# A change to a kernel

A Trainium2 kernel in raw Bass. Each change is traced through the code before it is run; then its result is given, and at the end why.

## The inputs

From the reference program:

~~~python
D_MODEL = 1024
BATCH = 1
SEQ = 1024
DEPTH = 2
DEC_BATCH = 1
DEC_SEQ = 64
PAST_LEN = 1024
CHUNK = 64
D_MIX = D_MODEL
A_WIDTH = D_MIX // 2
A_BLOCKS = 8
A_BLOCK_W = A_WIDTH // A_BLOCKS
CONV_W = 4
LRU_C = 8.0
B_HEAD_DIM = 64
B_WIDTH = D_MIX // 4
B_HEADS = B_WIDTH // B_HEAD_DIM
IDX_HEADS = 8
IDX_DIM = 32
TOPK_MAX = 256
C_HALF = 32
C_HEAD_DIM = 2 * C_HALF
C_WIDTH = D_MIX // 4
C_HEADS = C_WIDTH // C_HEAD_DIM
Q_BLOCK = 128
EPS = 1e-6
IN_SIZES = (A_WIDTH, A_WIDTH, B_WIDTH, B_WIDTH, B_WIDTH, B_WIDTH, IDX_HEADS * IDX_DIM, IDX_DIM, IDX_HEADS,
            C_WIDTH, C_WIDTH, C_WIDTH, C_WIDTH)
D_IN = sum(IN_SIZES)
kernel_name = 'hybrid_rglru_dsa_diffattn_stream_step'
~~~

The reference program's inputs, by name, type and shape:

~~~text
x_prompt: float32 [1, 1024, 1024]
x_sample: float32 [1, 64, 1024]
cache_a_conv: float32 [2, 1, 3, 512]
state_a_h: float32 [2, 1, 512]
cache_b_k: float32 [2, 1, 1024, 4, 64]
cache_b_v: float32 [2, 1, 1024, 4, 64]
cache_b_kidx: float32 [2, 1, 1024, 32]
cache_c_k: float32 [2, 1, 1024, 4, 64]
cache_c_v: float32 [2, 1, 1024, 4, 64]
norm_pre: float32 [2, 1024]
norm_post: float32 [2, 1024]
w_in: float32 [2, 1024, 3368]
w_out: float32 [2, 1024, 1024]
a_conv_w: float32 [2, 4, 512]
a_conv_b: float32 [2, 512]
a_rg_w: float32 [2, 8, 64, 64]
a_rg_b: float32 [2, 512]
a_in_w: float32 [2, 8, 64, 64]
a_in_b: float32 [2, 512]
a_lambda: float32 [2, 512]
c_lam_q1: float32 [2, 32]
c_lam_k1: float32 [2, 32]
c_lam_q2: float32 [2, 32]
c_lam_k2: float32 [2, 32]
c_subln: float32 [2, 64]
~~~

## The kernel

This version passes the check below. Parts that the changes do not touch are left out, as marked.

~~~python
import concourse.bass as bass
from concourse import mybir
from contextlib import ExitStack
DEPTH = 2
P = 128
DM = 1024
KT = DM // P
NPR, NSA = 1024, 64
N = NPR + NSA
NT = 9
SAMPLE = NT - 1
PAST = 1024
AW = 512
AJ = AW // P
TAPS = 4
AXW = (TAPS - 1) + NPR + (TAPS - 1) + NSA
ACW = AXW - (TAPS - 1)
AS0 = NPR + TAPS - 1
HB, DB = 4, 64
HC, DC = 4, 64
CHALF = 32
HI, DI = 8, 32
TOPK = 256
EPS = 1e-6
LRU_C = 8.0
BW = 256
UW = 256
BANK = 512
LOWEST = -3.4028234663852886e38
MASKED = -1e30
UNITS = ["iq", "ik", "ax0", "ax1", "ag0", "ag1", "ck", "cq", "bk", "bq", "bv", "bg", "cv", "cg"]
RING = 2
C_CONVW, C_CONVB, C_RB, C_IB, C_LAM, C_BUF, C_H0 = 0, 16, 20, 24, 28, 32, 44
C_GPRE, C_INIT, C_LAMV, C_SUB = 48, 56, 58, 58 + 4 * CHALF
C_N = C_SUB + DC
def rows(t):
    return P if t < SAMPLE else NSA
def width(t):
    return P * (t + 1) if t < SAMPLE else PAST + NSA
def pieces(w):
    return [(c, min(BANK, w - c)) for c in range(0, w, BANK)]
def even_pieces(w):
    n = -(-w // BANK)
    assert w % (2 * n) == 0 or w == PAST + NSA
    return [(c, BANK * i, min(-(-w // n) + -(-w // n) % 2, w - c)) for i, c in
            enumerate(range(0, w, -(-w // n) + -(-w // n) % 2))]
SCORED = [t for t in range(NT) if width(t) > TOPK]
SC0, _at = {}, 0
for _t in SCORED:
    SC0[_t] = _at
    _at += width(_t)
SCW = _at
IXW = SCW // 2 + N
ORDER = [0, 1, 2, SAMPLE, 3, 4, 5, 6, 7]
BITS = 31
SPLITS = [8, 8, BITS - 16]
def schedule():
    units = [(t, kind, h) for t in ORDER for kind in "CB" for h in range(4)]
    steps = []
    per = 8
    waiting = []
    def qk(i):
        return [("qk", i, m) for m in range(2 if units[i][1] == "C" else 1)]
    steps += qk(0)
    for i, (t, kind, h) in enumerate(units):
        nk = -(-width(t) // P)
        groups = [("tr", i, g) for g in range(-(-nk // 4))]
        nxt = qk(i + 1) if i + 1 < len(units) else []
        if nxt:
            steps.append(nxt.pop(0))
        if i:
            steps.append(("pv", i - 1))
        while groups or nxt:
            if groups:
                steps.append(groups.pop(0))
            if nxt:
                steps.append(nxt.pop(0))
        if i % per == 1 and i >= per:
            steps.append(("ytr", i // per - 1))
            waiting.append(i // per - 1)
        if i > per * (ORDER.index(SAMPLE) + 1) + 2 and i % per in (3, 5, 7) and waiting:
            steps.append(("proj", waiting.pop(0)))
    steps.append(("pv", len(units) - 1))
    steps.append(("ytr", NT - 1))
    for n in waiting + [NT - 1]:
        steps.append(("proj", n))
    return units, steps
ATT, STEPS = schedule()
SLOTJOBS = [("xt", t) for t in range(NT)] + [("fm", "iq", 0), ("fm", "iq", 1), ("fm", "ik", 0), ("iwt",), ("iw",)]
for _t in SCORED:
    SLOTJOBS += [("iqs", _t, 0), ("iqs", _t, 1)] if _t == SCORED[0] else []
    for _h in range(HI):
        SLOTJOBS.append(("ix", _t, _h))
        if _h in (3, 5) and _t != SCORED[-1]:
            SLOTJOBS.append(("iqs", SCORED[SCORED.index(_t) + 1], _h // 4))
SLOTJOBS += [("fm", u, s) for u in UNITS[2:6] for s in range(2)]
SLOTJOBS += [("ga", j, g) for j in range(AJ) for g in range(2)]
SLOTJOBS += [("fm", u, s) for u in UNITS[6:10] for s in range(2)]
TMG = [(0, 4), (4, 8), (8, 9)]
SLOTJOBS += [("tm", u, g) for u in UNITS[10:] for g in range(len(TMG))]
SLOTJOBS += [s for s in STEPS if s[0] in ("qk", "proj")]
SLOT = {k: n for n, k in enumerate(SLOTJOBS)}
UNIT_END = {u: ("fm", u, 1) for u in UNITS[:10]} | {u: ("tm", u, 2) for u in UNITS[10:]} | {"ik": ("iwt",)}
MAPS = [s for s in STEPS if s[0] == "qk"]
TJOB = {k: n for n, k in enumerate([s for s in STEPS if s[0] in ("tr", "ytr")])}
def groups_of(i):
    return -(-(-(-width(ATT[i][0]) // P)) // 4)
def build(nc, x0, w_in, acst, gate_w, npost, w_out, ckT, kidxT, vcache,
          y, o_k, o_ik, o_v, o_conv, o_h):
    f32, bf16, i32, u16 = mybir.dt.float32, mybir.dt.bfloat16, mybir.dt.int32, mybir.dt.uint16
    ALU = mybir.AluOpType
    ACT = mybir.ActivationFunctionType
    X = mybir.AxisListType.X
    ctx = ExitStack()
    with ctx:
        f32r = mybir.dt.float32r
        room = [nc.sbuf_base]
        def region(name, cols):
            at = (room[0] + 31) // 32 * 32
            room[0] = at + 4 * cols
            return nc.alloc_sbuf_tensor_at(name, [P, cols], f32, offset=at), at
        def rounded(name, cols, at):
            return nc.alloc_sbuf_tensor_at(name, [P, cols], f32r, offset=at)
        def sb(name, cols, dt=f32):
            at = (room[0] + 31) // 32 * 32
            room[0] = at + cols * (2 if dt == bf16 else 4)
            return nc.alloc_sbuf_tensor_at(name, [P, cols], dt, offset=at)
# ... lines 128 to 135 left out
        r_res, at_res = region("r_res", DM)
        gpost = sb("gpost", DM)
# ... lines 138 to 151 left out
        wo = r_xn[:, 0:KT * DM].rearrange("p (k n) -> p k n", k=KT)
        qk = r_qk[:, :].rearrange("p (c n) -> p c n", c=8)
# ... lines 154 to 164 left out
        yTb = r_ax[:, 0:4 * N].rearrange("p (c n) -> p c n", c=4)
        ag = r_ag[:, :].rearrange("p (j n) -> p j n", j=AJ)
# ... lines 167 to 176 left out
        qpb = r_sc[:, 4 * N:4 * N + 4 * P].rearrange("p (h c n) -> p h c n", h=2, c=2)
        ixh = r_ix[:, :].bitcast(bf16)
        unsel = {t: ixh[:, SC0[t]:SC0[t] + width(t)] for t in SCORED}
        eqs = ixh[:, SCW:SCW + N]
        eqn = r_ix[:, :].bitcast(u16)[:, SCW + N:SCW + 2 * N]
        sc = {t: r_sc[:, SC0[t]:SC0[t] + width(t)] for t in SCORED}
        ex = [r_sc[:, b * N:(b + 1) * N] for b in range(4)]
        ring = [r_w[:, b * KT * UW:(b + 1) * KT * UW].rearrange("p (k n) -> p k n", k=KT) for b in range(RING)]
        pT = [r_w[:, b * NT * P:(b + 1) * NT * P].rearrange("p (k n) -> p k n", k=NT) for b in range(2)]
        yt = [r_w[:, 2 * NT * P + b * 512:2 * NT * P + (b + 1) * 512] for b in range(2)]
        ysq = r_w[:, 2 * NT * P + 1024:2 * NT * P + 1024 + DC]
        mixsq = r_w[:, :].bitcast(bf16)[:, 2 * (2 * NT * P + 1024 + DC):2 * (2 * NT * P + 1024 + DC) + DM]
        wg = r_res[:, :].rearrange("p (j g n) -> p j g n", j=AJ, g=2)
        res = r_res
        ssx, rsx = sm[:, 0:NT], sm[:, 16:16 + NT]
        iw = sm[:, 32:32 + NT * HI].rearrange("p (t h) -> p t h", t=NT)
        cnt, need = sm[:, 104:111], sm[:, 112:119]
        bitf = sm[:, 120:121]
        sp4, nsp8 = sm[:, 124:128], sm[:, 220:224]
        spt = sm[:, 128:144].rearrange("p (a j) -> p a j", a=4)
        lams = sm[:, 144:148]
        nlam = sm[:, 148:149]
        negm = sm[:, 152:156]
        den = sm[:, 156:160]
        rden = sm[:, 160:164]
        mixc = sm[:, 164:166]
        msc, rsc = sm[:, 168:172], sm[:, 172:176]
        sso, rso = sm[:, 176:178], sm[:, 178:180]
        hl = sm[:, 184:192].rearrange("p (j g) -> p j g", j=AJ)
        cvl = sm[:, 192:216].rearrange("p (j g c) -> p j g c", j=AJ, g=2)
        lamp = sm[:, 216:217]
        v, smask, cb, kb = smi[:, 0:7], smi[:, 7:14], smi[:, 14:21], smi[:, 21:28]
        bitv = smi[:, 28:29]
        lamjunk = sb("lamjunk", CHALF)
        sub2 = sb("sub2", DC)
        ps = ctx.enter_context(nc.psum_tensor("ps", [P, 8 * BANK], f32))
        slot_ap = [ps[:, 0:3 * BANK], ps[:, 3 * BANK:6 * BANK]]
        tbank = ps[:, 6 * BANK:7 * BANK]
        obank = ps[:, 7 * BANK:7 * BANK + DC]
        SEMS = []
        def sem(name):
            s = ctx.enter_context(nc.semaphore(name))
            SEMS.append(s)
            return s
        filled = [sem("filled_a"), sem("filled_b")]
        drained = [sem("drained_a"), sem("drained_b")]
        t_filled, t_drained = sem("t_filled"), sem("t_drained")
        o_filled, o_drained = sem("o_filled"), sem("o_drained")
        x_in = [sem("x_in0"), sem("x_in1")]
        cst_in, wg_zero, wg_in = sem("cst_in"), sem("wg_zero"), sem("wg_in")
        w_ready = [sem("w_ready0"), sem("w_ready1")]
        ikc_in = sem("ikc_in")
        ss_ready, rs_ready, xs_ready = sem("ss_ready"), sem("rs_ready"), sem("xs_ready")
        rl_used = sem("rl_used")
        pads = sem("pads")
        conv_done, cvl_done = sem("conv_done"), sem("cvl_done")
        sp_e, sp_ready = sem("sp_e"), sem("sp_ready")
        dve_step, pool_step = sem("dve_step"), sem("pool_step")
        tanh_ready, ez_ready, ez1_ready = sem("tanh_ready"), sem("ez_ready"), sem("ez1_ready")
        ikf_ready, high_ready, kc_high, kc_low = sem("ikf_ready"), sem("high_ready"), sem("kc_high"), sem("kc_low")
        qc_ready, qb_ready, qp_zero = sem("qc_ready"), sem("qb_ready"), sem("qp_zero")
# ... lines 238 to 250 left out
        setup = ctx.enter_context(nc.semaphore("setup"))
        copied = [ctx.enter_context(nc.semaphore("copied%d" % t)) for t in range(NT)]
        with nc.Block() as block:
            @block.sync
            def _(sp):
                for t in range(NT):
                    sp.dma_start(y[P * t:P * t + rows(t), :], x0[P * t:P * t + rows(t), :]).then_inc(copied[t], 16)
            @block.vector
            def _(dve):
                dve.wait_ge(setup, 4)
                idr = r_xn[:, 0:P]
                nc.vector.tensor_copy(idr, ident[:, :]).then_inc(setup, 1)
                dve.wait_ge(setup, 5)
                fold = r_xn[:, P:P + DI]
                nc.vector.tensor_tensor(fold, idr[:, 0:DI], idr[:, DI:2 * DI], ALU.add).then_inc(setup, 1)
                dve.wait_ge(setup, 6)
                nc.vector.tensor_tensor(fold, fold, idr[:, 2 * DI:3 * DI], ALU.add).then_inc(setup, 1)
                dve.wait_ge(setup, 7)
                nc.vector.tensor_tensor(fold, fold, idr[:, 3 * DI:4 * DI], ALU.add).then_inc(setup, 1)
                dve.wait_ge(setup, 8)
                for n, m in enumerate((selh, sell)):
                    nc.vector.memset(m[:, :].bitcast(f32), 0.0).then_inc(setup, 1)
                    dve.wait_ge(setup, 9 + 3 * n)
                    for g in (n, n + 2):
                        nc.vector.tensor_copy(m[:, DI * g:DI * (g + 1)], fold).then_inc(setup, 1)
            @block.gpsimd
            def _(pool):
                nc.gpsimd.memset(ident[:, :], 0.0).then_inc(setup, 1)
                nc.gpsimd.memset(diagm[:, :], 0.0).then_inc(setup, 1)
                nc.gpsimd.memset(mhalf[:, :], -0.5)
                nc.gpsimd.memset(chunk[:, :], 0.0).then_inc(setup, 1)
                pool.wait_ge(setup, 3)
                nc.gpsimd.memset(chunk[0:64, 64:128], 1.0)
                nc.gpsimd.affine_select(out=ident[:, :], in_=ident[:, :], compare_op=ALU.not_equal, fill=1.0,
                                        base=0, pattern=[[-1, P]], channel_multiplier=1).then_inc(setup, 1)
                nc.gpsimd.affine_select(out=diagm[:, :], in_=diagm[:, :], compare_op=ALU.not_equal, fill=MASKED,
                                        base=0, pattern=[[-1, P]], channel_multiplier=1)
        def on_slot(key, w=3 * BANK, r=P):
            return slot_ap[SLOT[key] % 2][0:r, 0:w]
        def wait_filled(eng, key):
            n = SLOT[key]
            eng.wait_ge(filled[n % 2], n // 2 + 1)
        def wait_drained(eng, key):
            n = SLOT[key]
            eng.wait_ge(drained[n % 2], n // 2 + 1)
        def drains(ins, key):
            return ins.then_inc(drained[SLOT[key] % 2], 1)
        def tokens_ready(eng):
            wait_drained(eng, ("tm", UNITS[-1], 1))
            wait_drained(eng, ("tm", UNITS[-1], 2))
        def sample_v(kt, kind, h):
            col = {"B": 0, "C": 2}[kind] * BW + DB * h
            if kt < PAST // P:
                return vc[:, kt, (0 if kind == "B" else BW) + DB * h:(0 if kind == "B" else BW) + DB * (h + 1)], P
            return vg[0:NSA, SAMPLE, col:col + DB], NSA
        def evac_pT(eng, copy, i, g):
            t = ATT[i][0]
            r, w = rows(t), width(t)
            eng.wait_ge(t_filled, TJOB[("tr", i, g)] + 1)
            if i >= 2 and g == 0:
                eng.wait_ge(o_filled, i - 1)
# ... lines 312 to 316 left out
            if w % P and k1 < 4 * g + 4 and k1 == w // P:
                ins = copy(pT[i % 2][0:w % P, k1, 0:r], src[0:w % P, k1 - k0, 0:r])
            ins.then_inc(t_drained, 1)
        def combine(dve, link, i, f):
            t, kind, h = ATT[i]
# ... lines 322 to 324 left out
            for m in range(maps):
                wait_drained(dve, ("qk", i, m))
            d = [den[0:r, (f + m) % 4:(f + m) % 4 + 1] for m in range(2)]
            rr = [rden[0:r, 2 * (i % 2) + m:2 * (i % 2) + m + 1] for m in range(2)]
# ... lines 329 to 337 left out
        def divide(dve, i, link):
            t, kind, h = ATT[i]
            n, r = i // 8, rows(t)
            vec = nc.vector
            dve.wait_ge(o_filled, i + 1)
            if n >= 2 and kind == "C" and h == 0:
                dve.wait_ge(t_filled, TJOB[("ytr", n - 2)] + 1)
            if kind == "C" and h == 0 and n >= 1:
                dve.wait_ge(y_ready, 2 * n - 1)
            col = (BW if kind == "C" else 0) + DC * h
            yy = yt[n % 2][0:r, col:col + DC]
            vec.tensor_scalar(yy, obank[0:r, :], rden[0:r, 2 * (i % 2):2 * (i % 2) + 1], None,
                              ALU.mult).then_inc(o_drained, 1)
            dve.wait_ge(o_drained, i + 1)
            if kind == "C":
                vec.scalar_tensor_tensor(ysq[0:r, :], yy, 1.0 / DC, yy, ALU.mult, ALU.mult,
                                         accum_out=msc[0:r, h:h + 1]).then_inc(yh_ready, 1)
        with nc.Fori(0, DEPTH) as layer:
            with nc.Block() as block:
                @block.sync
                def _(sp):
                    def load_x(t):
                        r0 = P * t
                        if t >= 2:
                            sp.wait_ge(xs_ready, t - 1)
                        sp.wait_ge(copied[t], 16)
                        sp.dma_start(xt[t % 2][0:rows(t), :], y[r0:r0 + rows(t), :]).then_inc(x_in[t % 2], 16)
                    def load_unit(u):
                        if u >= RING:
                            wait_filled(sp, UNIT_END[UNITS[u - RING]])
                        sp.dma_start(ring[u % RING], w_in[layer, u]).then_inc(w_ready[u % RING], 16)
# ... lines 369 to 378 left out
                    for half in range(2):
                        hp = slice(64 * half, 64 * half + 64)
                        sp.dma_start(wg[hp, :, :, 64 * half:64 * half + 64], gate_w[layer, half])\
                          .then_inc(wg_in, 16)
                    sp.dma_start(gpost[:, :], npost[layer]).then_inc(gpost_in, 16)
                    load_unit(2)
                    sp.wait_ge(ikf_ready, 1)
# ... lines 386 to 405 left out
                    def finish(n):
                        t = ORDER[n]
                        r, r0 = rows(t), P * t
                        if n >= 1:
                            sp.wait_ge(res_ready, n)
                        sp.dma_start(xres[0:r, :], y[r0:r0 + r, :]).then_inc(xres_in, 16)
                    def store(n):
                        t = ORDER[n]
                        r, r0 = rows(t), P * t
                        sp.wait_ge(res_ready, n + 1)
                        sp.dma_start(y[r0:r0 + r, :], res[0:r, :]).then_inc(y_stored, 16)
# ... lines 417 to 427 left out
                def _(pool):
                    steps = [0]
                    def link(ins):
                        steps[0] += 1
                        ins.then_inc(pool_step, 1)
                        pool.wait_ge(pool_step, steps[0])
                    nc.gpsimd.memset(r_res[:, :], 0.0).then_inc(wg_zero, 1)
                    for t in range(NT):
                        r = rows(t)
                        pool.wait_ge(ss_ready, t + 1)
                        link(nc.gpsimd.tensor_scalar(rsx[0:r, t:t + 1], ssx[0:r, t:t + 1], 1.0 / DM, EPS,
                                                     ALU.mult, ALU.add))
                        nc.gpsimd.tensor_tensor(rsx[0:r, t:t + 1], rsx[0:r, t:t + 1], mhalf[0:r, 0:1],
                                                ALU.pow).then_inc(rs_ready, 1)
                    pool.wait_ge(cst_in, 16)
                    link(nc.gpsimd.tensor_scalar(sub2[:, :], cst[:, C_SUB:C_SUB + DC],
                                                 cst[:, C_INIT + 1:C_INIT + 2], None, ALU.mult))
                    wait_drained(pool, ("fm", "ax1", 0))
                    wait_drained(pool, ("fm", "ax1", 1))
                    for j in range(AJ):
                        nc.gpsimd.tensor_copy(cvl[:, j, 0, :], ax[j][:, NPR:NPR + 3])
                        ins = nc.gpsimd.tensor_copy(cvl[:, j, 1, :], ax[j][:, AXW - 3:AXW])
                    ins.then_inc(cvl_done, 1)
                    for j in range(AJ):
                        wait_drained(pool, ("ga", j, 1))
                        nc.gpsimd.tensor_tensor(ac[j], ac[j], tw[2 * (j % 2) + 1], ALU.mult).then_inc(gx_done, 1)
                        q = ax[j][:, 0:ACW]
                        pool.wait_ge(tanh_ready, j + 1)
                        nc.gpsimd.tensor_scalar(q, q, 1.0, None, ALU.add).then_inc(ez1_ready, 1)
                        pool.wait_ge(ez1_ready, j + 1)
                        nc.gpsimd.tensor_tensor(q, q, tw[2 * (j % 2)], ALU.mult).then_inc(decay_done, 1)
                    pool.wait_ge(gx_done, AJ)
                    pool.wait_ge(root_ready, 1)
                    for j in range(AJ):
                        nc.gpsimd.tensor_tensor(ac[j], ac[j], tw[j], ALU.mult).then_inc(u_ready, 1)
                    for j in range(AJ):
                        pool.wait_ge(h_ready, 2 * j + 2)
                        if j == 0:
                            wait_drained(pool, ("fm", "ag1", 0))
                            wait_drained(pool, ("fm", "ag1", 1))
                        nc.gpsimd.tensor_tensor(ag[:, j, 0:NPR], ag[:, j, 0:NPR], tw[j][:, 0:NPR], ALU.mult)
                        nc.gpsimd.tensor_tensor(ag[:, j, NPR:N], ag[:, j, NPR:N], tw[j][:, AS0:ACW],
                                                ALU.mult).then_inc(ya_ready, 1)
                    pool.wait_ge(sel_ready, len(SCORED))
                    nc.gpsimd.memset(qpc, 0.0)
                    nc.gpsimd.memset(qpb, 0.0).then_inc(qp_zero, 1)
                    pool.wait_ge(qp_zero, 1)
                    for key in (("fm", "cq", 0), ("fm", "cq", 1), ("fm", "bq", 0), ("fm", "bq", 1)):
                        wait_drained(pool, key)
                    def pad_c(n):
                        t, r = ORDER[n], rows(ORDER[n])
                        if n:
                            wait_filled(pool, ("qk", 8 * n - 5, 1))
                        for g in range(4):
                            rg = slice(CHALF * g, CHALF * (g + 1))
                            ins = nc.gpsimd.tensor_copy(qpc[rg, g // 2, g % 2, :, 0:r],
                                                        qk[rg, QK0["cq"]:QK0["cq"] + 2, P * t:P * t + r])
                            if g < 3:
                                link(ins)
                        ins.then_inc(qc_ready, 1)
                        pool.wait_ge(qc_ready, n + 1)
                    def pad_b(n):
                        t, r = ORDER[n], rows(ORDER[n])
                        if n:
                            wait_filled(pool, ("qk", 8 * n - 1, 0))
                        for g in range(2):
                            rg = slice(DB * g, DB * (g + 1))
                            ins = nc.gpsimd.tensor_copy(qpb[rg, g, :, 0:r],
                                                        qk[rg, QK0["bq"]:QK0["bq"] + 2, P * t:P * t + r])
                            if g < 1:
                                link(ins)
                        ins.then_inc(qb_ready, 1)
                        pool.wait_ge(qb_ready, n + 1)
                    pad_c(0)
                    pad_b(0)
                    for s in STEPS:
# ... lines 504 to 508 left out
                        if s[0] == "pv":
# ... lines 510 to 513 left out
                            yy = yt[n % 2]
                            pool.wait_ge(o_drained, s[1] + 1)
                            if kind == "C":
                                pool.wait_ge(yh_ready, HC * (n + 1))
                                link(nc.gpsimd.tensor_scalar(rsc[0:r, :], msc[0:r, :], EPS, None, ALU.add))
                                link(nc.gpsimd.tensor_tensor(rsc[0:r, :], rsc[0:r, :], mhalf[0:r, :], ALU.pow))
                                c3 = yy[0:r, BW:2 * BW].rearrange("p (h d) -> p h d", h=HC)
                                g3 = vg[0:r, t, 3 * BW:4 * BW].rearrange("p (h d) -> p h d", h=HC)
                                if n == 0:
                                    tokens_ready(pool)
                                link(nc.gpsimd.tensor_tensor(
                                    c3, c3, rsc[0:r, :].unsqueeze(2).to_broadcast([r, HC, DC]), ALU.mult))
                                link(nc.gpsimd.tensor_tensor(
                                    c3, c3, sub2[0:r, :].unsqueeze(1).to_broadcast([r, HC, DC]), ALU.mult))
                                nc.gpsimd.tensor_tensor(c3, c3, g3, ALU.mult).then_inc(y_ready, 1)
                            else:
                                nc.gpsimd.tensor_tensor(yy[0:r, 0:BW], yy[0:r, 0:BW], vg[0:r, t, BW:2 * BW],
                                                        ALU.mult).then_inc(y_ready, 1)
                        elif s[0] == "proj":
                            n = s[1]
                            t = ORDER[n]
                            r = rows(t)
                            b = n % 2
                            pool.wait_ge(sso_ready, n + 1)
                            link(nc.gpsimd.tensor_scalar(rso[0:r, b:b + 1], sso[0:r, b:b + 1], 1.0 / DM, EPS,
                                                         ALU.mult, ALU.add))
                            nc.gpsimd.tensor_tensor(rso[0:r, b:b + 1], rso[0:r, b:b + 1], mhalf[0:r, 0:1],
                                                    ALU.pow).then_inc(rso_ready, 1)
                            wait_drained(pool, s)
                            pool.wait_ge(xres_in, 16 * (n + 1))
                            nc.gpsimd.tensor_tensor(res[0:r, :], res[0:r, :], xres[0:r, :], ALU.add)\
                              .then_inc(res_ready, 1)
                @block.scalar
                def _(act):
                    for t in range(NT):
                        r = rows(t)
                        act.wait_ge(x_in[t % 2], 16 * (t // 2 + 1))
                        if t:
                            act.wait_ge(ss_ready, t)
                        nc.scalar.activation(xsq[0:r, :], xt[t % 2][0:r, :], ACT.Square,
                                             accum_out=ssx[0:r, t:t + 1]).then_inc(ss_ready, 1)
# ... lines 555 to 594 left out
                    def stack_out(t, half):
                        key = ("iqs", t, half)
                        r = rows(t)
                        wait_filled(act, key)
                        if t in SCORED[2:] and half == 0:
                            wait_filled(act, ("ix", SCORED[SCORED.index(t) - 2], HI - 1))
                        src = on_slot(key).rearrange("p (g n) -> p g n", g=3)[:, 0:2, 0:2 * r]\
                            .rearrange("p g (c n) -> p g c n", c=2)
                        drains(nc.scalar.activation(iqs4[SCORED.index(t) % 2][:, 2 * half:2 * half + 2, :, 0:r], src,
                                                    ACT.Copy), key)
# ... lines 605 to 632 left out
                    for j in range(AJ):
                        b = 2 * (j % 2)
                        for g, dst in enumerate((tw[b], tw[b + 1])):
                            key = ("ga", j, g)
                            if j >= 2:
                                act.wait_ge(decay_done if g == 0 else gx_done, j - 1)
                            wait_filled(act, key)
                            bias = cst[:, (C_RB, C_IB)[g] + j:(C_RB, C_IB)[g] + j + 1]
# ... lines 641 to 658 left out
                    for u in UNITS[10:]:
                        for g, (t0, t1) in enumerate(TMG):
# ... lines 661 to 669 left out
                            drains(nc.scalar.activation(vg[0:r, t0:t1, c:c + BW], src, fn), key)
                    act.wait_ge(sel_ready, len(SCORED))
                    nmap = 0
                    for s in STEPS:
                        if s[0] == "qk":
# ... lines 675 to 679 left out
                            if i >= 2:
                                last = TJOB[("tr", i - 2, groups_of(i - 2) - 1)]
                                act.wait_ge(t_filled, last + 1)
                            ins = nc.scalar.activation(ex[2 * (i % 2) + m][0:r, 0:w], on_slot(s, w, r), ACT.Exp,
                                                       bias=negm[0:r, c:c + 1], accum_out=den[0:r, c:c + 1])
                            drains(ins, s)
                            nmap += 1
                        elif s[0] == "tr" and ATT[s[1]][1] == "C":
                            i, g = s[1], s[2]
                            evac_pT(act, nc.scalar.copy, i, g)
                        elif s[0] == "ytr":
                            n = s[1]
                            t = ORDER[n]
                            r = rows(t)
                            act.wait_ge(t_filled, TJOB[s] + 1)
                            src = tbank.rearrange("p (c n) -> p c n", c=4)[:, :, 0:r]
                            nc.scalar.activation(yTb[:, :, P * t:P * t + r], src, ACT.Copy).then_inc(t_drained, 1)
                        elif s[0] == "proj":
                            n = s[1]
                            r = rows(ORDER[n])
                            wait_filled(act, s)
                            if n >= 1:
                                act.wait_ge(sso_ready, n)
                            if n >= 2:
                                act.wait_ge(rso_ready, n - 1)
                            nc.scalar.activation(mixsq[0:r, :], on_slot(s, DM, r), ACT.Square,
                                                 accum_out=sso[0:r, n % 2:n % 2 + 1]).then_inc(sso_ready, 1)
                @block.vector
                def _(dve):
                    steps = [0]
                    def link(ins):
                        steps[0] += 1
                        ins.then_inc(dve_step, 1)
                        dve.wait_ge(dve_step, steps[0])
                    vec = nc.vector
                    dve.wait_ge(cst_in, 16)
                    for q in range(2):
                        a = cst[:, C_LAMV + 2 * q * CHALF:C_LAMV + (2 * q + 1) * CHALF]
# ... lines 718 to 723 left out
                    def scale_x(t):
                        r = rows(t)
                        dve.wait_ge(rs_ready, t + 1)
                        if t >= 2:
                            n = SLOT[("xt", t - 2)]
                            dve.wait_ge(filled[n % 2], n // 2 + 1)
                        vec.tensor_scalar(xs[t % 2][0:r, :], xt[t % 2][0:r, :], rsx[0:r, t:t + 1], None,
                                          ALU.mult).then_inc(xs_ready, 1)
# ... lines 732 to 797 left out
                    def count(bound, last_inc):
                        for c, t in enumerate(SCORED):
                            b = bound if isinstance(bound, float) else bound[0:rows(t), c:c + 1]
                            ins = vec.tensor_scalar(unsel[t][0:rows(t), :], sc[t][0:rows(t), :], b, None,
                                                    ALU.is_ge, ALU.add, accum_out=cnt[0:rows(t), c:c + 1])
                        return ins
# ... lines 804 to 810 left out
                    def search(rounds):
                        base = steps[0]
                        per = 4
                        with dve.Fori(0, rounds) as i:
                            vec.scalar_tensor_tensor(cb, v, bitv, smask, ALU.bitwise_or, ALU.bitwise_xor)\
                               .then_inc(dve_step, 1)
                            dve.wait_ge(dve_step, i * per + (base + 1))
                            count(cb.bitcast(f32), None).then_inc(dve_step, 1)
                            dve.wait_ge(dve_step, i * per + (base + 2))
                            vec.tensor_scalar(kb, cnt, float(TOPK), bitf, ALU.is_ge, ALU.mult).then_inc(dve_step, 1)
                            dve.wait_ge(dve_step, i * per + (base + 3))
                            vec.tensor_tensor(v, v, kb, ALU.bitwise_or)
                            vec.tensor_scalar(bitv, bitf, 0.5, None, ALU.mult)
                            vec.tensor_scalar(bitf, bitf, 0.5, None, ALU.mult).then_inc(dve_step, 1)
                            dve.wait_ge(dve_step, i * per + (base + 4))
                        steps[0] = base + per * rounds
                    search(SPLITS[0])
# ... lines 828 to 883 left out
                    for s in STEPS:
# ... lines 885 to 895 left out
                               .then_inc(negm_ready, 1)
                            nmap += 1
                        elif s[0] == "tr":
                            i, g = s[1], s[2]
                            if g == 0 and i == len(ATT) - 1:
                                combine(dve, link, i, first[i])
                            if ATT[i][1] == "B":
                                evac_pT(dve, vec.tensor_copy, i, g)
                            if g == 0 and i >= 1:
                                divide(dve, i - 1, link)
                        elif s[0] == "pv" and s[1] == len(ATT) - 1:
                            divide(dve, s[1], link)
                        elif s[0] == "proj":
                            n = s[1]
                            r = rows(ORDER[n])
                            dve.wait_ge(rso_ready, n + 1)
                            if n == 0:
                                dve.wait_ge(gpost_in, 16)
                            else:
                                dve.wait_ge(y_stored, 16 * n)
                            drains(vec.scalar_tensor_tensor(res[0:r, :], on_slot(s, DM, r), rso[0:r, n % 2:n % 2 + 1],
                                                            gpost[0:r, :], ALU.mult, ALU.mult), s)
                @block.tensor
                def _(pe):
                    def wait_free(key):
                        n = SLOT[key]
                        if n >= 2:
                            pe.wait_ge(drained[n % 2], n // 2)
                    def fills(ins, key):
                        ins.then_inc(filled[SLOT[key] % 2], 1)
                    for t in range(NT):
                        r = rows(t)
                        key = ("xt", t)
                        wait_free(key)
                        pe.wait_ge(xs_ready, t + 1)
                        for k in range(KT):
                            ins = nc.tensor.transpose(on_slot(key)[:, P * k:P * k + r], xs[t % 2][0:r, P * k:P * (k + 1)],
                                                      ident[0:r, 0:r])
                        fills(ins, key)
                    def unit_in(u):
                        n = UNITS.index(u)
                        pe.wait_ge(w_ready[n % RING], 16 * (n // RING + 1))
                        return ring[n % RING]
                    def channels(u, s):
                        key = ("fm", u, s)
                        w = unit_in(u)
                        wait_free(key)
                        for c0, cn in pieces(N):
                            for k in range(KT):
                                ins = nc.tensor.matmul(on_slot(key)[:, c0:c0 + cn], w[:, k, P * s:P * (s + 1)],
                                                       xnT[:, k, c0:c0 + cn], start=(k == 0), stop=(k == KT - 1))
                        fills(ins, key)
                    wait_drained(pe, ("xt", NT - 2))
                    wait_drained(pe, ("xt", NT - 1))
                    channels("iq", 0)
                    channels("iq", 1)
# ... lines 952 to 959 left out
                    wait_free(("iw",))
                    wait_drained(pe, ("iwt",))
                    for t in range(NT):
                        ins = nc.tensor.transpose(on_slot(("iw",))[0:rows(t), HI * t:HI * (t + 1)],
                                                  iwT[:, P * t:P * t + rows(t)], ident[0:HI, 0:HI])
                    fills(ins, ("iw",))
                    def stack(t, half):
                        key = ("iqs", t, half)
                        r = rows(t)
                        wait_free(key)
                        for g in (2 * half, 2 * half + 1):
                            rg = slice(DI * g, DI * (g + 1))
                            b0 = BANK * (g % 2)
                            for n, m in enumerate((selh, sell)):
                                ins = nc.tensor.matmul(on_slot(key)[:, b0:b0 + 2 * r], m[rg, :],
                                                       iq3[n][rg, :, P * t:P * t + r], start=(n == 0), stop=(n == 1))
                        fills(ins, key)
                    pe.wait_ge(setup, 14)
                    for key in (("fm", "iq", 0), ("fm", "iq", 1), ("fm", "ik", 0)):
                        wait_drained(pe, key)
                    pe.wait_ge(kc_low, 1)
                    for t in SCORED:
                        r, w = rows(t), width(t)
                        if t == SCORED[0]:
                            stack(t, 0)
                            stack(t, 1)
                        wait_drained(pe, ("iqs", t, 0))
                        wait_drained(pe, ("iqs", t, 1))
                        for h in range(HI):
                            key = ("ix", t, h)
# ... lines 990 to 1007 left out
                    for u in UNITS[2:6]:
                        channels(u, 0)
                        channels(u, 1)
                    pe.wait_ge(wg_in, 32)
                    for j in range(AJ):
                        pe.wait_ge(conv_done, j + 1)
# ... lines 1014 to 1037 left out
                    for s in STEPS:
                        if s[0] == "qk":
# ... lines 1040 to 1042 left out
                            if t == SAMPLE and not seen_sample:
                                pe.wait_ge(kc_in, 32)
                                seen_sample = True
                            wait_free(s)
# ... lines 1047 to 1050 left out
                            if h == 0 and m == 0:
                                pe.wait_ge(qc_ready if kind == "C" else qb_ready, i // 8 + 1)
                            cc = (2 if kind == "C" else 0) + h // 2
                            masked = unsel.get(t) if kind == "B" else None
                            if masked is not None:
                                pe.wait_ge(sel_ready, SCORED.index(t) + 1)
                            parts = pieces(w)
                            if t < SAMPLE and masked is None:
# ... lines 1059 to 1076 left out
                        elif s[0] == "tr":
# ... lines 1078 to 1081 left out
                            if n:
                                pe.wait_ge(t_drained, n)
                            if g == 0:
                                pe.wait_ge(comb_ready, i + 1)
                            for k in range(4 * g, min(4 * g + 4, -(-w // P))):
                                kn = min(P, w - P * k)
# ... lines 1088 to 1090 left out
                        elif s[0] == "pv":
                            i = s[1]
                            t, kind, h = ATT[i]
                            r, w = rows(t), width(t)
                            pe.wait_ge(t_drained, TJOB[("tr", i, groups_of(i) - 1)] + 1)
                            if i:
                                pe.wait_ge(o_drained, i)
                            nk = -(-w // P)
                            for k in range(nk):
# ... lines 1100 to 1105 left out
                                                       start=(k == 0), stop=(k == nk - 1))
                            ins.then_inc(o_filled, 1)
                        elif s[0] == "ytr":
                            n = s[1]
                            t = ORDER[n]
                            r = rows(t)
                            pe.wait_ge(t_drained, TJOB[s])
                            pe.wait_ge(y_ready, 2 * n + 2)
                            for c in range(4):
                                ins = nc.tensor.transpose(tbank[:, P * c:P * c + r],
                                                          yt[n % 2][0:r, P * c:P * (c + 1)], ident[0:r, 0:r])
                            ins.then_inc(t_filled, 1)
                        else:
                            n = s[1]
                            t = ORDER[n]
                            r = rows(t)
                            wait_free(s)
                            pe.wait_ge(t_drained, TJOB[("ytr", n)] + 1)
                            if n == 0:
                                pe.wait_ge(wo_in, 16)
                                pe.wait_ge(ya_ready, AJ)
                            for c0, cn in pieces(DM):
                                for k in range(KT):
                                    yk = ag[:, k, :] if k < AJ else yTb[:, k - AJ, :]
                                    ins = nc.tensor.matmul(on_slot(s)[0:r, c0:c0 + cn], yk[:, P * t:P * t + r],
                                                           wo[:, k, c0:c0 + cn], start=(k == 0), stop=(k == KT - 1))
                            fills(ins, s)
            nums = sorted(s.num for s in SEMS)
            nc.sync.sem_clear(range(nums[0], nums[-1] + 1))
            nc.all_engine_barrier()
def kernel(x_prompt, x_sample, cache_a_conv, state_a_h, cache_b_k, cache_b_v, cache_b_kidx, cache_c_k, cache_c_v,
           norm_pre, norm_post, w_in, w_out, a_conv_w, a_conv_b, a_rg_w, a_rg_b, a_in_w, a_in_b, a_lambda,
           c_lam_q1, c_lam_k1, c_lam_q2, c_lam_k2, c_subln):
    import math
    import numpy as np
    import concourse.bacc as bacc
    from concourse.bass_utils import run_bass_kernel_spmd
    L = DEPTH
    f = np.float32
# ... lines 1145 to 1151 left out
    def cols(name):
        a, n = col[name]
        return w[..., a:a + n]
# ... lines 1155 to 1162 left out
    def channels(a, n):
        return np.asarray(a).reshape(L, n, AJ, P).transpose(0, 3, 1, 2)
# ... lines 1165 to 1176 left out
    def heads_first(a):
        return np.asarray(a).reshape(L, PAST, 2, P).transpose(0, 3, 2, 1)
# ... lines 1179 to 1194 left out
    args = [nc.dram_tensor(n, a.shape, mybir.dt.float32, kind="ExternalInput").ap() for n, a in arrays.items()]
    args += [nc.dram_tensor(n, s, mybir.dt.float32, kind="ExternalOutput").ap() for n, s in outs.items()]
# ... lines 1197 to 1205 left out
    def group(g):
        s = slice(0, NPR) if g == 0 else slice(NPR, N)
        return [c(o_conv[g]), c(o_h[g]), c(o_k[0][:, None, s]), c(o_v[0][:, None, s]), c(o_ik[:, None, s]),
                c(o_k[1][:, None, s]), c(o_v[1][:, None, s])]
    return tuple([c(y[None, 0:NPR]), c(y[None, NPR:N])] + group(0) + group(1))
~~~

## The check

Each version is built for the chip and then run in the instruction-level simulator with its race detector on. The run must end, and the outputs must be finite and agree with the reference within bounds. A version can fail by a data race, a semaphore race, a deadlock, NaN or inf, wrong values, a read of memory that it has not written, or a refusal by the build. The simulator fills memory that was never written with NaN and refuses most reads of bytes that still belong to an earlier tile.

## Change 1, to the kernel above

~~~diff
--- before.py
+++ after.py
@@ -51,39 +51,52 @@
     _at += width(_t)
 SCW = _at
 IXW = SCW // 2 + N
-ORDER = [0, 1, 2, SAMPLE, 3, 4, 5, 6, 7]
+ORDER = [2, SAMPLE, 0, 1, 3, 4, 5, 6, 7]
 BITS = 31
 SPLITS = [8, 8, BITS - 16]
+FIRST_PROJ = 3
+YTR = 2
 def schedule():
     units = [(t, kind, h) for t in ORDER for kind in "CB" for h in range(4)]
     steps = []
     per = 8
     waiting = []
+    finish = []
     def qk(i):
         return [("qk", i, m) for m in range(2 if units[i][1] == "C" else 1)]
+    def some_proj():
+        if not waiting:
+            return []
+        n, q = waiting.pop(0)
+        return [("proj", n, q)] + ([("square", n)] if q == 3 else [])
     steps += qk(0)
     for i, (t, kind, h) in enumerate(units):
         nk = -(-width(t) // P)
         groups = [("tr", i, g) for g in range(-(-nk // 4))]
         nxt = qk(i + 1) if i + 1 < len(units) else []
-        if nxt:
-            steps.append(nxt.pop(0))
+        fill = some_proj() if i >= per * (ORDER.index(SAMPLE) + 1) + FIRST_PROJ else []
+        steps += nxt[:1]
         if i:
             steps.append(("pv", i - 1))
-        while groups or nxt:
-            if groups:
-                steps.append(groups.pop(0))
-            if nxt:
-                steps.append(nxt.pop(0))
-        if i % per == 1 and i >= per:
+        if finish:
+            steps.append(("rows", finish.pop(0)))
+        steps += nxt[1:] + fill + groups[:1]
+        if fill and fill[-1][0] == "square":
+            finish.append(fill[-1][1])
+        steps += groups[1:]
+        if i % per == YTR and i >= per:
             steps.append(("ytr", i // per - 1))
-            waiting.append(i // per - 1)
-        if i > per * (ORDER.index(SAMPLE) + 1) + 2 and i % per in (3, 5, 7) and waiting:
-            steps.append(("proj", waiting.pop(0)))
+            waiting += [(i // per - 1, q) for q in range(4)]
     steps.append(("pv", len(units) - 1))
+    steps += [("rows", n) for n in finish]
+    while waiting:
+        f = some_proj()
+        steps += f + ([("rows", f[-1][1])] if len(f) > 1 else [])
     steps.append(("ytr", NT - 1))
-    for n in waiting + [NT - 1]:
-        steps.append(("proj", n))
+    waiting += [(NT - 1, q) for q in range(4)]
+    while waiting:
+        f = some_proj()
+        steps += f + ([("rows", f[-1][1])] if len(f) > 1 else [])
     return units, steps
 ATT, STEPS = schedule()
 SLOTJOBS = [("xt", t) for t in range(NT)] + [("fm", "iq", 0), ("fm", "iq", 1), ("fm", "ik", 0), ("iwt",), ("iw",)]
@@ -98,7 +111,7 @@
 SLOTJOBS += [("fm", u, s) for u in UNITS[6:10] for s in range(2)]
 TMG = [(0, 4), (4, 8), (8, 9)]
 SLOTJOBS += [("tm", u, g) for u in UNITS[10:] for g in range(len(TMG))]
-SLOTJOBS += [s for s in STEPS if s[0] in ("qk", "proj")]
+SLOTJOBS += [s for s in STEPS if s[0] == "qk"]
 SLOT = {k: n for n, k in enumerate(SLOTJOBS)}
 UNIT_END = {u: ("fm", u, 1) for u in UNITS[:10]} | {u: ("tm", u, 2) for u in UNITS[10:]} | {"ik": ("iwt",)}
 MAPS = [s for s in STEPS if s[0] == "qk"]
@@ -186,8 +199,10 @@
         yt = [r_w[:, 2 * NT * P + b * 512:2 * NT * P + (b + 1) * 512] for b in range(2)]
         ysq = r_w[:, 2 * NT * P + 1024:2 * NT * P + 1024 + DC]
         mixsq = r_w[:, :].bitcast(bf16)[:, 2 * (2 * NT * P + 1024 + DC):2 * (2 * NT * P + 1024 + DC) + DM]
+        mixsq2 = mixsq.rearrange("p (s b) -> p s b", s=2)
         wg = r_res[:, :].rearrange("p (j g n) -> p j g n", j=AJ, g=2)
         res = r_res
+        res2, gpost2 = (a[:, :].rearrange("p (s b) -> p s b", s=2) for a in (r_res, gpost))
         ssx, rsx = sm[:, 0:NT], sm[:, 16:16 + NT]
         iw = sm[:, 32:32 + NT * HI].rearrange("p (t h) -> p t h", t=NT)
         cnt, need = sm[:, 104:111], sm[:, 112:119]
@@ -213,6 +228,7 @@
         slot_ap = [ps[:, 0:3 * BANK], ps[:, 3 * BANK:6 * BANK]]
         tbank = ps[:, 6 * BANK:7 * BANK]
         obank = ps[:, 7 * BANK:7 * BANK + DC]
+        mixb = ps[:, 2 * BANK:4 * BANK].rearrange("p (s b) -> p s b", s=2)
         SEMS = []
         def sem(name):
             s = ctx.enter_context(nc.semaphore(name))
@@ -222,6 +238,7 @@
         drained = [sem("drained_a"), sem("drained_b")]
         t_filled, t_drained = sem("t_filled"), sem("t_drained")
         o_filled, o_drained = sem("o_filled"), sem("o_drained")
+        mix_filled, mix_drained = sem("mix_filled"), sem("mix_drained")
         x_in = [sem("x_in0"), sem("x_in1")]
         cst_in, wg_zero, wg_in = sem("cst_in"), sem("wg_zero"), sem("wg_in")
         w_ready = [sem("w_ready0"), sem("w_ready1")]
@@ -286,7 +303,10 @@
                 nc.gpsimd.affine_select(out=diagm[:, :], in_=diagm[:, :], compare_op=ALU.not_equal, fill=MASKED,
                                         base=0, pattern=[[-1, P]], channel_multiplier=1)
         def on_slot(key, w=3 * BANK, r=P):
-            return slot_ap[SLOT[key] % 2][0:r, 0:w]
+            slot = slot_ap[SLOT[key] % 2][0:r, :]
+            if key[0] == "qk" and ATT[key[1]][0] != SAMPLE and SLOT[key] % 2:
+                slot = slot[:, BANK:]
+            return slot[:, 0:min(w, slot.shape[1])]
         def wait_filled(eng, key):
             n = SLOT[key]
             eng.wait_ge(filled[n % 2], n // 2 + 1)
@@ -529,17 +549,19 @@
                             else:
                                 nc.gpsimd.tensor_tensor(yy[0:r, 0:BW], yy[0:r, 0:BW], vg[0:r, t, BW:2 * BW],
                                                         ALU.mult).then_inc(y_ready, 1)
-                        elif s[0] == "proj":
+                        elif s[0] == "square":
                             n = s[1]
-                            t = ORDER[n]
-                            r = rows(t)
+                            r = rows(ORDER[n])
                             b = n % 2
                             pool.wait_ge(sso_ready, n + 1)
                             link(nc.gpsimd.tensor_scalar(rso[0:r, b:b + 1], sso[0:r, b:b + 1], 1.0 / DM, EPS,
                                                          ALU.mult, ALU.add))
                             nc.gpsimd.tensor_tensor(rso[0:r, b:b + 1], rso[0:r, b:b + 1], mhalf[0:r, 0:1],
                                                     ALU.pow).then_inc(rso_ready, 1)
-                            wait_drained(pool, s)
+                        elif s[0] == "rows":
+                            n = s[1]
+                            r = rows(ORDER[n])
+                            pool.wait_ge(mix_drained, n + 1)
                             pool.wait_ge(xres_in, 16 * (n + 1))
                             nc.gpsimd.tensor_tensor(res[0:r, :], res[0:r, :], xres[0:r, :], ALU.add)\
                               .then_inc(res_ready, 1)
@@ -694,15 +716,15 @@
                             act.wait_ge(t_filled, TJOB[s] + 1)
                             src = tbank.rearrange("p (c n) -> p c n", c=4)[:, :, 0:r]
                             nc.scalar.activation(yTb[:, :, P * t:P * t + r], src, ACT.Copy).then_inc(t_drained, 1)
-                        elif s[0] == "proj":
+                        elif s[0] == "square":
                             n = s[1]
                             r = rows(ORDER[n])
-                            wait_filled(act, s)
+                            act.wait_ge(mix_filled, n + 1)
                             if n >= 1:
                                 act.wait_ge(sso_ready, n)
                             if n >= 2:
                                 act.wait_ge(rso_ready, n - 1)
-                            nc.scalar.activation(mixsq[0:r, :], on_slot(s, DM, r), ACT.Square,
+                            nc.scalar.activation(mixsq2[0:r, :, :], mixb[0:r, :, :], ACT.Square,
                                                  accum_out=sso[0:r, n % 2:n % 2 + 1]).then_inc(sso_ready, 1)
                 @block.vector
                 def _(dve):
@@ -905,7 +927,7 @@
                                 divide(dve, i - 1, link)
                         elif s[0] == "pv" and s[1] == len(ATT) - 1:
                             divide(dve, s[1], link)
-                        elif s[0] == "proj":
+                        elif s[0] == "rows":
                             n = s[1]
                             r = rows(ORDER[n])
                             dve.wait_ge(rso_ready, n + 1)
@@ -913,8 +935,9 @@
                                 dve.wait_ge(gpost_in, 16)
                             else:
                                 dve.wait_ge(y_stored, 16 * n)
-                            drains(vec.scalar_tensor_tensor(res[0:r, :], on_slot(s, DM, r), rso[0:r, n % 2:n % 2 + 1],
-                                                            gpost[0:r, :], ALU.mult, ALU.mult), s)
+                            vec.scalar_tensor_tensor(res2[0:r, :, :], mixb[0:r, :, :],
+                                                            rso[0:r, n % 2:n % 2 + 1], gpost2[0:r, :, :],
+                                                     ALU.mult, ALU.mult).then_inc(mix_drained, 1)
                 @block.tensor
                 def _(pe):
                     def wait_free(key):
@@ -1115,21 +1138,29 @@
                                 ins = nc.tensor.transpose(tbank[:, P * c:P * c + r],
                                                           yt[n % 2][0:r, P * c:P * (c + 1)], ident[0:r, 0:r])
                             ins.then_inc(t_filled, 1)
-                        else:
-                            n = s[1]
+                        elif s[0] == "proj":
+                            n, part = s[1], s[2]
                             t = ORDER[n]
                             r = rows(t)
-                            wait_free(s)
-                            pe.wait_ge(t_drained, TJOB[("ytr", n)] + 1)
-                            if n == 0:
+                            if part == 0:
+                                if n:
+                                    pe.wait_ge(mix_drained, n)
+                                else:
+                                    last = 8 * ORDER.index(SAMPLE) + 7
+                                    wait_drained(pe, ("qk", last, 0))
+                                    wait_drained(pe, ("qk", last - 1, 0))
+                                pe.wait_ge(t_drained, TJOB[("ytr", n)] + 1)
+                            if n == 0 and part == 0:
                                 pe.wait_ge(wo_in, 16)
                                 pe.wait_ge(ya_ready, AJ)
-                            for c0, cn in pieces(DM):
-                                for k in range(KT):
-                                    yk = ag[:, k, :] if k < AJ else yTb[:, k - AJ, :]
-                                    ins = nc.tensor.matmul(on_slot(s)[0:r, c0:c0 + cn], yk[:, P * t:P * t + r],
-                                                           wo[:, k, c0:c0 + cn], start=(k == 0), stop=(k == KT - 1))
-                            fills(ins, s)
+                            c0, k0 = BANK * (part // 2), KT // 2 * (part % 2)
+                            for k in range(k0, k0 + KT // 2):
+                                yk = ag[:, k, :] if k < AJ else yTb[:, k - AJ, :]
+                                ins = nc.tensor.matmul(mixb[0:r, part // 2, :],
+                                                       yk[:, P * t:P * t + r], wo[:, k, c0:c0 + BANK],
+                                                       start=(k == 0), stop=(k == KT - 1))
+                            if part == 3:
+                                ins.then_inc(mix_filled, 1)
             nums = sorted(s.num for s in SEMS)
             nc.sync.sem_clear(range(nums[0], nums[-1] + 1))
             nc.all_engine_barrier()
~~~

### Trace

1. Hunks in order.
   - Schedule: `ORDER` becomes [2, 8, 0, 1, 3, 4, 5, 6, 7]. `proj` splits into four quarters plus `square` and `rows`. `ytr` moves to i % 8 == 2. The second map of unit i+1 now precedes `tr` of unit i.
   - `SLOTJOBS`: `proj` leaves the two PSUM slots.
   - Views `mixsq2`, `res2`, `gpost2`; `mixb` is PSUM banks 2 and 3; semaphores `mix_filled` and `mix_drained`.
   - `on_slot`: odd-slot `qk` tiles outside SAMPLE start one bank later.
   - Pool, ACT and DVE: the proj branch becomes `square` and/or `rows`.
   - PE: four quarter projections into `mixb`.

2. Schedule by hand. SAMPLE is at index 1, so fills start at i = 16+3 = 19. `ytr` 0 is at i=10 and `ytr` 1 at i=18, so `waiting` then holds eight quarters. i=19, 20, 21, 22 give proj (0,0) to (0,3), with `square` 0 at 22. At i=23 comes `rows` 0, then proj (1,0). `square` 1 is at 26 and `rows` 1 at 27. `ytr` 2 is appended at 26 after that trip's fill, so proj (2,0) is at 27, `square` 2 at 30, `rows` 2 at 31. From block 3 on, `ytr` n is at 8n+10, quarters at 8n+11 to 8n+14, `rows` at 8n+15. For n=7 that is 66, 67 to 70, 71. The tail gives pv 71, ytr 8, four quarters, square 8, rows 8. Each block gets one of each, in ascending n, and `rows` n always precedes proj (n+1, 0).

3. Do banks 2 and 3 overlap the slots? Slot A is banks 0-2 and slot B is 3-5. Prompt `qk` width is at most 128*8 = 1024. On slot A that is banks 0-1. On slot B `slot[:, BANK:]` gives banks 4-5, and `min(w, slot.shape[1])` keeps 1024 columns. So units from 16 on stay out of `mixb`. SAMPLE (1088 wide) does use bank 2 or bank 3, but only in units 8 to 15.

4. Is the SAMPLE use finished before proj (0,0)? `last = 8 * ORDER.index(SAMPLE) + 7` = 15. Units 14 and 15 are kind B, one map each, adjacent in `SLOTJOBS`, hence opposite parities. `wait_drained` on both covers every earlier drain of both slots, the `tm` and `fm` jobs included. A drain is ACT's exp, whose bias is the `negm` that DVE makes for that map, so DVE's maximum comes earlier. That closes the bank conflict at first use. The exact negm wait is left out.

5. Reuse of `mixb`. Part 0 for n>0 waits `mix_drained` n, incremented by DVE's `scalar_tensor_tensor` for `rows` n-1. DVE waited `rso_ready` n, Pool gives that after `sso_ready` n, and ACT gives that after its Square read. ACT and DVE therefore never read the banks together, and PE writes after both. Each wait is on an increment attached to the producing instruction. ACT reads after `mix_filled` n+1, attached to the last matmul of part 3; the Trainium skill (TensorE) states that matmuls complete in program order, so parts 0 to 2 are covered.

6. Accumulation. Part 0 runs k 0-3 with start at k=0 in bank 2; part 1 runs k 4-7 with stop at 7. Parts 2 and 3 repeat in bank 3. Other matmuls and transposes run between parts. Could they clear the bits? The PSUM page of the Trainium skill says `first_mm` clears only its own 2 KiB bank and written quadrants. Interleaved writes go to banks 0-1, 4-5, 6 and 7, so the open groups survive. Each output is 512 fp32, one bank. For SAMPLE (n=1), writes and reads both use 0:64 rows.

7. Operands. The two-bank views are contiguous 1024 columns read by ACT and DVE, and DVE has just one PSUM tensor input. `mixsq2` ends at bf16 column 6784+1024 = 7808 of 8192. `res2` and `gpost2` are views of filled buffers: `gpost_in` is waited at n=0 on DVE. Dimension shapes match as [r, 2, 512].

8. Small buffers. `sso` column n%2: ACT at `square` n waits `rso_ready` n-1, so Pool has consumed n-2. `rso` column n%2: Pool's `rows` n-2 waited `mix_drained` n-1 and precedes `square` n (rows 0 at 23, square 2 at 30), so DVE's read is over. `res`: DVE waits `y_stored` 16n; Pool adds after `mix_drained` n+1 and `xres_in` 16(n+1). SP needs `res_ready` n for the next `xres` load, given by Pool's `rows` n-1.

9. Does the new step order make a cycle? At i in the C part: qk(i+1,0), pv(i-1), rows, qk(i+1,1), fill, tr(i). qk(i+1,1) needs the slot of qk(i,1) drained, an earlier step. Its exp waits `t_filled` for the last tr of unit i-1, also earlier. Its `den` column was last used four maps back, by unit i-1, combined before. The combine of unit i must already be tied to the first map of i+1, since tr(i,0) formerly preceded the second map; its body is partly left out.

10. Pool blocks on a later step: at the pv where h is 3 it waits `o_drained` s[1]+1, given by DVE's divide in tr(s[1]+1, 0). Steps before that tr on PE, ACT or DVE must not need later Pool work. Take i=24, pv 23: the fill proj (1,1) needs nothing from Pool. Take i=28, pv 27: proj (2,1) likewise. `rows` 0 and 1 on DVE at 23 and 27 need Pool's `square` at 22 and 26, both before. `rows` 1 needs `y_stored` 16, from Pool's `rows` 0 at 23. No cycle.

11. Could Pool's `rows` at i=23 hold back the padding of block 3? DVE's `rows` 0 follows qk(24,0), which needs `qc_ready` 4. The trigger of `pad_c` is in omitted lines; its own wait is ("qk", 19, 1), filled at i=18, so padding well before 23 is possible. This remains the least visible place.

12. `ytr` at i=8n+10 needs `y_ready` 2n+2, from pv(8n+7), divided at tr(8n+8,0), earlier. The yt buffer is taken again by divide of unit 8n+16, after `t_filled` of `ytr` n. `TJOB` is recomputed from `STEPS`, and PE keeps one transpose job in flight, so `t_drained` values have one meaning. `yTb` is covered by `t_drained` TJOB+1 at part 0.

13. New `ORDER`. ACT and Pool wait `sel_ready` 7 before attention, and PE's first qk waits `qc_ready`, so starting with t=2 is safe. SAMPLE at unit 8 waits `kc_in` 32; the loads are in omitted SP lines. Pool's `tokens_ready` remains at n == 0. Both new semaphores go through `sem()` and are cleared with the rest; the barrier separates layers, so slot A's bank 2 in the next layer follows the last `rows`.

14. Weighing: no fault follows from the printed lines. The riskiest new access is proj (0,0) to (0,3) writing banks 2 and 3 after SAMPLE's scores, closed by the two `wait_drained` on units 15 and 14 and by the bank shift in `on_slot`. What stays open is a deadlock through unseen pad triggers or SP loads. The forecast is a pass.

Verdict before the run: it passes the check (chance of passing: 83 in 100).

### Result

The version passed the check.

## Why change 1 passed

A near version deadlocked:

~~~text
DeadlockException: Deadlock detected!
simulate(): machine quiescent with 5 timeline(s) still parked — deadlock:
  Core 0: DVE waits for PE, PE waits for DVE.
  The program has branches, so an instruction said to be still to come may never run.
  Core 0: DVE is stuck at I-2577 (EventSemaphore, just before kernel.py:336): t_filled (Sem104) is 41 and must be >= 42. PE I-4589 (Matmult, kernel.py:1111) adds 1 on each pass of its loop, and PE is stuck in that loop at I-5079; 128 more instructions would add to it.
[cut]
~~~

From that version to this one:

~~~diff
--- before.py
+++ after.py
@@ -79,9 +79,9 @@
         if i:
             steps.append(("pv", i - 1))
+        if finish:
+            steps.append(("rows", finish.pop(0)))
         steps += nxt[1:] + fill + groups[:1]
-        if finish and finish[0][1] <= i:
-            steps.append(("rows", finish.pop(0)[0]))
         if fill and fill[-1][0] == "square":
-            finish.append((fill[-1][1], i + 1))
+            finish.append(fill[-1][1])
         steps += groups[1:]
         if i % per == YTR and i >= per:
@@ -89,5 +89,5 @@
             waiting += [(i // per - 1, q) for q in range(4)]
     steps.append(("pv", len(units) - 1))
-    steps += [("rows", n) for n, _ in finish]
+    steps += [("rows", n) for n in finish]
     while waiting:
         f = some_proj()
~~~

The easiest place to break is trip i=23, the first where a `rows` step meets the next projection. On PE, `("proj", 1, 0)` waits `pe.wait_ge(mix_drained, n)` with n=1, an increment that DVE's `rows` 0 gives. The passing schedule emits `steps.append(("rows", finish.pop(0)))` before `steps += nxt[1:] + fill + groups[:1]`, so DVE reaches `rows` 0 without first needing `tr` 23.

The near version emitted `rows` 0 after that line. DVE then had to evacuate `tr` 23 first (unit 23 is kind B, so `evac_pT` runs on DVE), while PE had to pass `proj` (1,0) before issuing that transpose. The message matches by count: units 0 to 22 give 39 transpose jobs (8 for units 0-7, 24 for 8-15, 7 for 16-22), and `ytr` 0 and 1 add two. So `TJOB[("tr", 23, 0)]` is 41 and its wait is 42, as in "t_filled (Sem104) is 41 and must be >= 42". That PE's I-5079 is the `mix_drained` wait is likely; the message does not name it.

The deciding rule comes from the code: both engines walk one `STEPS` list in order. Bank reuse holds too: `wait_drained` on units 15 and 14 guards the first write, `mix_drained` the later ones.

The trace in hindsight. The forecast was right. Step 2 decided it with "`rows` n always precedes proj (n+1, 0)", together with the `mix_drained` wait in step 5. 

The trace never asked what would follow if `rows` 0 stood behind `tr` 23. Step 10 tried i=24 and i=28 for cycles through Pool, not the PE and DVE pair at i=23, and step 14 ranked the SAMPLE bank reuse as riskiest.

Steps 4, 9, 11 and 13 rested partly on left-out lines: the negm wait, the body of `combine`, the pad triggers and the SP loads. The result settles for the simulator that none of these deadlocks or races. It settles nothing about the chip.

To carry over. When several engines walk one step list and a step is split, find each new wait (here PE's `mix_drained` before `proj` part 0) and check that the step giving its increment comes before every step in which the incrementing engine needs later work from the waiting one.
